# A change to a kernel

A Trainium2 kernel in Tile. Each change is traced through the code before it is run; then its result is given, and at the end why.

## The inputs

From the reference program:

~~~python
D_MODEL = 2048
BATCH = 1
SEQ = 256
DEPTH = 1
DEC_BATCH = 8
DEC_SEQ = 1
PAST_LEN = 2048
PAGE_SIZE = 128
HEAD_DIM = 64
ATT_WIDTH = D_MODEL // 2
N_Q_HEADS = ATT_WIDTH // HEAD_DIM
N_KV_HEADS = 4
GQA_GROUP = N_Q_HEADS // N_KV_HEADS
KV_WIDTH = N_KV_HEADS * HEAD_DIM
RWKV_WIDTH = D_MODEL - ATT_WIDTH
RWKV_HEADS = RWKV_WIDTH // HEAD_DIM
WINDOW = 128
BLOCK = 128
N_BUCKETS = 32
MAX_DISTANCE = 128
DECAY_LORA = 64
AAA_LORA = 64
GATE_LORA = 128
D_FF = 5504
ATT_COLS = ATT_WIDTH + 2 * KV_WIDTH
SHIFT_COLS = 3 * RWKV_WIDTH + DECAY_LORA + AAA_LORA + GATE_LORA
IN_COLS = ATT_COLS + SHIFT_COLS
RMS_EPS = 1e-5
GN_EPS = 64e-5
FFN_RES = 0.5
kernel_name = "hymba_swa_sink_rwkv7_macaron_step"
~~~

The reference program's inputs, by name, type and shape:

~~~text
x_prompt: float32 [1, 256, 2048]
x_sample: float32 [8, 1, 2048]
cache_k: float32 [1, 8, 128, 4, 64]
cache_v: float32 [1, 8, 128, 4, 64]
state_wkv: float32 [1, 8, 16, 64, 64]
state_shift: float32 [1, 8, 3328]
rel_bias: float32 [32, 16]
ffn1_norm: float32 [1, 2048]
ffn1_w_gate: float32 [1, 2048, 5504]
ffn1_w_up: float32 [1, 2048, 5504]
ffn1_w_down: float32 [1, 5504, 2048]
mix_norm: float32 [1, 2048]
w_in: float32 [1, 2048, 4864]
attn_sinks: float32 [1, 16]
shift_mu: float32 [1, 3328]
decay_w0: float32 [1, 1024]
decay_w2: float32 [1, 64, 1024]
aaa_a0: float32 [1, 1024]
aaa_a2: float32 [1, 64, 1024]
gate_g2: float32 [1, 128, 1024]
key_k: float32 [1, 1024]
key_a: float32 [1, 1024]
bonus_r_k: float32 [1, 16, 64]
ln_x_w: float32 [1, 1024]
ln_x_b: float32 [1, 1024]
w_out: float32 [1, 2048, 2048]
ffn2_norm: float32 [1, 2048]
ffn2_w_gate: float32 [1, 2048, 5504]
ffn2_w_up: float32 [1, 2048, 5504]
ffn2_w_down: float32 [1, 5504, 2048]
final_norm: float32 [2048]
~~~

## The kernel

This version passes the check below. Parts that the changes do not touch are left out, as marked.

~~~python
import math
from contextlib import ExitStack, nullcontext
import numpy as np
import concourse.bass as bass
import concourse.tile as tile
from concourse import mybir
F32 = mybir.dt.float32
F32R = mybir.dt.float32r
AF = mybir.ActivationFunctionType
ALU = mybir.AluOpType
AX = mybir.AxisListType
P = 128
NP = 256
NB = 8
T = NP + NB
D = 2048
KD = 16
FF = 5504
NF = 43
NPAIR = 8
NSH = 26
NIN = 38
HALF = (slice(0, 64), slice(64, 128))
PARTS = [8, 7, 7, 7, 7, 7]
BATCH = [2, 2, 2, 2]
CH, NRAW, NHL = 4, 6, 4
NACC, NM = 3, 5
NS, NH, NT, NLD = 53, 40, 27, 6
NGM, NKR, NUV, NTT = 10, 5, 3, 2
NSTEP = 4
DWAIT = (8, 8, 8, 4)
LOP = (8,)
PW = (2, 1, 3, 2, 2)
ALPHA = math.exp(-0.5)
LKV = 26
SEQ = [("b", i) for i in range(4)] + [("kv", i) for i in range(4)] + [("q", i) for i in range(8)]
PASS = [[0, 1, 2, 3, 4, 5], [8, 9, 10, 11, 12, 13, 14, 15], [6, 7]]
VG1, VGM, VG2, VGF = 0, 16, 32, 48
VMU, VKK, VKA, VA0, VRK, VLW, VLB, VSK, VSD = 64, 90, 98, 106, 114, 122, 130, 138, 154
NVEC = 155
CID, CBO, CCM, CTR, CMK = 0, 128, 256, 384, 512
def body(tc, I, O):
    nc = tc.nc
    V, A, G, TE, SP = nc.vector, nc.scalar, nc.gpsimd, nc.tensor, nc.sync
    cnt = [0]
    def uid(s):
        cnt[0] += 1
        return f"{s}{cnt[0]}"
    def tt(e, out, a, b, op):
        return e.tensor_tensor(out=out, in0=a, in1=b, op=op)
    def stt(out, a, s, b, op0, op1):
        return V.scalar_tensor_tensor(out=out, in0=a, scalar=s, in1=b, op0=op0, op1=op1)
    def ts(e, out, a, s1, op0, s2=None, op1=None):
        k = {} if op1 is None else dict(op1=op1)
        e.tensor_scalar(out=out, in0=a, scalar1=s1, scalar2=s2, op0=op0, **k)
    def act(out, in_, f, **k):
        return A.activation(out=out, in_=in_, func=f, **k)
    def bc(ap, shape):
        return ap.broadcast_to(list(shape))
    def mm(out, lhsT, rhs, start=True, stop=True, **k):
        TE.matmul(out, lhsT, rhs, start=start, stop=stop, **k)
    tasks = []
    def tick():
        for g in list(tasks):
            if next(g, tasks) is tasks:
                tasks.remove(g)
    def drain(only):
        while any(g in only for g in tasks):
            tick()
    def spawn(g):
        tasks.append(g)
        return g
    def pause(n):
        for _ in range(n):
            yield
    with ExitStack() as ctx:
        cp = ctx.enter_context(tc.tile_pool(name="cp", bufs=1))
        sp = ctx.enter_context(tc.tile_pool(name="sp", bufs=1))
        wp = ctx.enter_context(tc.tile_pool(name="wp", bufs=1))
        pp = ctx.enter_context(tc.tile_pool(name="pp", bufs=1, space=bass.MemoryType.PSUM))
        dp = ctx.enter_context(tc.tile_pool(name="dp", bufs=1, space=bass.MemoryType.DRAM))
        cur = [None]
        def slot(shape=(P, T), dt=F32):
            return sp.tile(list(shape), dt, tag="s", bufs=NS, name=uid("s"))
        def tmp(shape=(P, T), dt=F32):
            pool, n = cur[0]
            return pool.tile(list(shape), dt, tag="t", bufs=n, name=uid("t"))
        def acc():
            return pp.tile([P, 512], F32, tag="acc", bufs=NACC, name=uid("acc"))
        def mp():
            return pp.tile([P, 512], F32, tag="m", bufs=NM, name=uid("m"))
        def chunk(src, n, e, ahead=True):
            w = n * P
            with tc.high_priority() if ahead else nullcontext():
                raw = wp.tile([P, CH * P], F32, tag="raw", bufs=NRAW, name=uid("raw"))
                hi = wp.tile([P, CH * P], F32R, tag="hi", bufs=NHL, name=uid("hi"))
                lo = wp.tile([P, CH * P], F32R, tag="lo", bufs=NHL, name=uid("lo"))
                SP.dma_start(raw[:, :w], src)
                A.copy(hi[:, :w], raw[:, :w])
                tt(e, lo[:, :w], raw[:, :w], hi[:, :w].bitcast(F32), ALU.subtract)
            return hi, lo
        def gemm(ps, src, xs, step=None, rng=None, pool=False, ahead=True):
            n = len(xs)
            for k0 in range(0, n, CH):
                k1 = min(n, k0 + CH)
                if rng and k0 not in rng:
                    continue
                hi, lo = chunk(src[:, k0 * P:k1 * P], k1 - k0, G if pool and k0 in LOP else V, ahead)
                for k in range(k0, k1):
                    xh, xl = xs[k]
                    c = slice((k - k0) * P, (k - k0 + 1) * P)
                    mm(ps[:, :T], hi[:, c], xh, k == 0, False)
                    mm(ps[:, :T], hi[:, c], xl, False, False)
                    mm(ps[:, :T], lo[:, c], xh, False, k == n - 1)
                if step:
                    step()
        vec = cp.tile([P, NVEC], F32, name="vec")
        C = cp.tile([P, 640], F32, name="C")
        ss = cp.tile([P, NSH, NB], F32, name="ss")
        ones = cp.tile([P, P], F32, name="ones")
        G.memset(ones, 1.0)
        eps = cp.tile([P, 2], F32, name="eps")
        G.memset(eps[:, 0:1], 1e-5)
        G.memset(eps[:, 1:2], 64e-5)
        act(eps[:, 0:1], eps[:, 0:1], AF.Copy)
        def vc(i):
            return vec[:, i:i + 1]
        class Norm:
            def __init__(self, col):
                self.col, self.xs, self.sums = col, [], [[], []]
            def split(self, x, pin=False):
                g = vc(self.col + len(self.xs))
                hi, lo = slot(dt=F32R), slot(dt=F32R)
                keep = tc.keep_in_program_order if pin else lambda i: i
                keep(act(hi, x, AF.Copy, scale=g))
                keep(stt(lo, x, g, hi.bitcast(F32), ALU.mult, ALU.subtract))
                self.xs.append((hi, lo))
            def square(self, x, e=0, pin=False):
                sq = slot()
                keep = tc.keep_in_program_order if pin else lambda i: i
                if e:
                    keep(tt(V, sq, x, x, ALU.mult))
                else:
                    keep(act(sq, x, AF.Square))
                self.sums[e].append(sq)
                if len(self.sums[e]) == 3:
                    a, b, c = self.sums[e]
                    keep(tt((G, V)[e], b, b, a, ALU.add))
                    self.sums[e] = [b, c]
            def rstd(self, r):
                ps = mp()
                p = self.sums[0] + self.sums[1]
                for i, q in enumerate(p):
                    mm(ps[:, :T], ones, q, i == 0, i == len(p) - 1)
                act(r, ps[:, :T], AF.Sqrt, scale=1.0 / D, bias=eps[:, 0:1])
                V.reciprocal(r, r)
                return r
        def early(pi):
            keep = tc.keep_in_program_order
            if pi == 1:
                keep(A.dma_start(C, I["cst"]))
                keep(A.dma_start(ss, I["shs"]))
            elif pi in (2, 3):
                nm, ck = (("ks", "ck"), ("vs", "cv"))[pi - 2]
                keep(A.dma_start(O[nm][:, 0:127, :], I[ck][:, 1:128, :]))
        def ffn(nrm, xr, gu, dn, nxt, load=None):
            rstd = None
            f0 = 0
            for pi, nf in enumerate(PARTS):
                hs = [None] * nf
                late = []
                if load:
                    early(pi)
                first = load and pi == 0
                if first:
                    banks = [acc() for _ in range(NACC)] + [mp() for _ in range(NM)]
                    n0 = len(banks) // 2
                    for k in range(CH):
                        load(k)
                    for k0 in range(0, KD, CH):
                        xs = nrm.xs + [None] * (KD - len(nrm.xs))
                        for i, ps in enumerate(banks):
                            gemm(ps, gu[i // 2, i % 2], xs, rng=(k0,), ahead=False)
                            if i >= len(banks) - CH and k0 + CH < KD:
                                load(k0 + CH + i - len(banks) + CH)
                    for f in range(n0):
                        raw = [tmp(), tmp()]
                        V.tensor_copy(raw[0], banks[2 * f][:, :T])
                        A.copy(raw[1], banks[2 * f + 1][:, :T])
                        late.append((f, *raw))
                for f in range(f0 + n0 if first else f0, f0 + nf):
                    pgu = [acc(), acc()]
                    if first and f == n0:
                        sq = iter(range(KD))
                        def step():
                            for k in [x for _, x in zip(range(2), sq)]:
                                nrm.square(xr[k], k % 2, True)
                    else:
                        step = None
                    for ps, w in zip(pgu, (gu[f, 0], gu[f, 1])):
                        gemm(ps, w, nrm.xs, step)
                    last = f == f0 + nf - 1
                    if rstd is None:
                        rstd = nrm.rstd(tmp())
                    late.append((f, *(x[:, :T] for x in pgu)))
                    now = [late.pop()] + late[:(len(late) if last else 1)]
                    late = [] if last else late[1:]
                    for j, pg, pu in now:
                        E = V if last else G
                        g = tmp()
                        tt(V, g, pg, rstd, ALU.mult)
                        s = tmp()
                        act(s, g, AF.Silu)
                        u = tmp()
                        tt(V, u, pu, rstd, ALU.mult)
                        tt(E, u, u, s, ALU.mult)
                        hi, lo = tmp(dt=F32R), tmp(dt=F32R)
                        A.copy(hi, u)
                        tt(E, lo, u, hi.bitcast(F32), ALU.subtract)
                        hs[j - f0] = (hi, lo)
                if pi == len(PARTS) - 1:
                    nrm.xs = None
                for o in range(KD):
                    ps = acc()
                    gemm(ps, dn[o, :, f0 * P:(f0 + nf) * P], hs)
                    stt(xr[o], ps[:, :T], 0.5, xr[o], ALU.mult, ALU.add)
                    if pi == len(PARTS) - 1:
                        nxt(o)
                f0 += nf
        def first_ffn(n2):
            n1 = Norm(VG1)
            xr = []
            A.dma_start(vec, I["vec"])
            def load(k0):
                n1.split(xr[k0], k0 >= CH)
            def nxt(o):
                n2.split(xr[o])
                n2.square(xr[o])
                A.dma_start(xsp[o], xr[o])
            with tc.tile_pool(name="f1", bufs=1) as fp:
                cur[0] = (fp, NH)
                for q in range(4):
                    xg = fp.tile([P, 4, T], F32, tag="x", bufs=4, name=uid("x"))
                    for j in ((0, 2), (2, 4)) if q == 0 else ((0, 4),):
                        A.dma_start(xg[:, j[0]:j[1]], I["xT"][:, q * 4 + j[0]:q * 4 + j[1], :])
                    xr += [xg[:, j] for j in range(4)]
                ffn(n1, xr, I["gu1"], I["dn1"], nxt, load)
        def mixing(n2, n3):
            with tc.tile_pool(name="mx", bufs=1) as mx:
                cur[0] = (mx, NT)
                return mixing_body(mx, n2, n3)
        def mixing_body(mx, n2, n3):
            def fix(shape, name):
                return mx.tile(list(shape), F32, name=name)
            def ring(shape, tag, bufs):
                return mx.tile(list(shape), F32, tag=tag, bufs=bufs, name=uid(tag))
            def load(src, shape):
                t = ring(shape, "ld", NLD)
                SP.dma_start(t, src)
                return t
            ident, bo, cm = C[:, CID:CID + P], C[:, CBO:CBO + P], C[:, CCM:CCM + P]
            tri, msk = C[:, CTR:CTR + P], C[:, CMK:CMK + P]
            shc = fix((P, NSH, NB + 1), "shc")
            XD = fix((P, 6, NPAIR, NB), "XD")
            gdec = fix((P, NPAIR, NB), "gdec")
            bvdec = fix((P, NPAIR, NB), "bvdec")
            wc = fix((P, NPAIR, 4), "wc")
            tw = fix((65, T), "tw")
            G.memset(tw[64:65, :], 1.0)
            rs = fix((P, T), "rs")
            qd = fix((P, 2, NB, 4), "qd")
            XR = fix((P, 6, 64), "XR")
            yr = fix((P, 64), "yr")
            sa = fix((P, 64), "sa")
            yd = fix((P, 64), "yd")
            nbat = len(BATCH)
            scr = [dp.tile([BATCH[b] * 16, 1024], F32, tag=f"sa{b}", name=f"sa{b}") for b in range(nbat)]
            scr2 = [dp.tile([BATCH[b] * 16, 1024], F32, tag=f"sb{b}", name=f"sb{b}") for b in range(nbat)]
            mixed = [None] * 16
            have = [False]
            def win(t):
                ps = acc()
                gemm(ps, I["win"][t], n2.xs, tick, pool=True)
                if not have[0]:
                    n2.rstd(rs)
                    have[0] = True
                return ps
            def shifted(t, d):
                ps = win(t)
                pj = ring((P, 268), "pj", 3)
                G.memset(pj[:, 0:1], 0.0)
                with tc.high_priority():
                    tt(V, pj[:, 1:1 + T], ps[:, :T], rs, ALU.mult)
                G.tensor_copy(shc[:, t, :], pj[:, NP:NP + NB + 1])
                tt(G, d[:, :NP], pj[:, 0:NP], pj[:, 1:NP + 1], ALU.subtract)
                tt(G, d[:, NP:], ss[:, t, :], pj[:, NP + 1:NP + 1 + NB], ALU.subtract)
                stt(d, d, vc(VMU + t), pj[:, 1:1 + T], ALU.mult, ALU.add)
                return d
            la, sgl = fix((P, T), "la"), fix((P, T), "sgl")
            class Batch:
                pass
            def c4(x):
                return x[:, :NP].rearrange("p (c t) -> p c t", c=4)
            def prep(p, bt, k, xrr, xk, xv):
                lw = load(I["lw"][p], (P, 256))
                zp = mp()
                for tb in range(2):
                    mm(zp[:, tb * P:(tb + 1) * P], tw[0:65, tb * P:(tb + 1) * P], lw[0:65, 0:P])
                mm(zp[:, 256:264], lw[0:65, 0:P], tw[0:65, NP:T])
                ap = mp()
                mm(ap[:, :T], lw[64:128, P:2 * P], la[64:128, :])
                sg, a = tmp(), tmp()
                act(sg, zp[:, :T], AF.Sigmoid)
                act(a, ap[:, :T], AF.Sigmoid, bias=vc(VA0 + p))
                kk, sq = tmp(), tmp()
                act(kk, xk, AF.Copy, scale=vc(VKK + p))
                act(sq, kk, AF.Square)
                bor = tmp((P, P))
                ts(G, bor, bo, vc(VRK + p), ALU.mult)
                yield from pause(PW[0])
                nps = mp()
                mm(nps[:, :T], bo, sq)
                cps = mp()
                for tb in range(2):
                    mm(cps[:, tb * P:(tb + 1) * P], sg[:, tb * P:(tb + 1) * P], tri)
                nr = tmp()
                act(nr, nps[:, :T], AF.Sqrt)
                V.reciprocal(nr, nr)
                cv = cps[:, :NP].rearrange("p (c t) -> p c t", c=4)
                W, Wi = tmp((P, 4, 65)), tmp((P, 4, 64))
                G.memset(W[:, :, 0:1], 1.0)
                act(W[:, :, 1:65], cv, AF.Exp, scale=-ALPHA)
                act(Wi, cv, AF.Exp, scale=ALPHA)
                tc.keep_in_program_order(act(XD[:, 1, p, :], sg[:, NP:T], AF.Exp, scale=-ALPHA))
                G.tensor_copy(wc[:, p, :], W[:, :, 64])
                yield from pause(PW[1])
                b, kx, rk = tmp(), tmp(), tmp()
                stt(kk, nr, 1e12, kk, ALU.min, ALU.mult)
                tt(G, b, kk, a, ALU.mult)
                ts(V, a, a, 1.0, ALU.subtract, vc(VKA + p), ALU.mult)
                stt(kx, a, 1.0, xk, ALU.add, ALU.mult)
                tt(G, rk, xrr, kx, ALU.mult)
                yield
                BK, KR = ring((P, 4, 2, 64), "bk", 2), ring((P, 3, 4, 64), "kr", NKR)
                bt.KR[k] = KR
                stt(KR[:, 0], c4(kk), -1.0, W[:, :, 0:64], ALU.mult, ALU.mult)
                tt(G, KR[:, 1], c4(xrr), W[:, :, 1:65], ALU.mult)
                for h in range(2):
                    r = HALF[h]
                    tt(G, BK[r, :, h, :], c4(b)[r], Wi[r], ALU.mult)
                    tt(G, BK[r, :, 1 - h, :], c4(kx)[r], Wi[r], ALU.mult)
                for i, src in ((0, kk), (2, b), (3, xv), (4, kx), (5, xrr)):
                    G.tensor_copy(XD[:, i, p, :], src[:, NP:T])
                vp = mp()
                for tb in range(2):
                    TE.transpose(vp[:, tb * P:(tb + 1) * P], xv[:, tb * P:(tb + 1) * P], ident)
                for e in range(2):
                    for h in range(2):
                        A.copy(bt.UV[HALF[1 - h], e:4:2, k, HALF[h]],
                               vp[HALF[e], :256].rearrange("p (c t) -> p c t", c=2)[:, :, HALF[h]])
                yield from pause(PW[2])
                bps = mp()
                mm(bps[:, :T], bor, rk)
                bv = tmp()
                bt.bv[k] = bv
                tt(V, bv, bps[:, :T], xv, ALU.mult)
                G.tensor_copy(bvdec[:, p, :], bv[:, NP:T])
                yield
                for h in range(2):
                    r = HALF[h]
                    gp = mp()
                    for c in range(4):
                        mm(gp[:, c * P:(c + 1) * P], BK[r, c, :, :], KR[r, 0:2, c, :])
                    gm = ring((P, 4, P), "gm", NGM)
                    bt.Gm[k][h] = gm
                    tt(V, gm, gp.rearrange("p (c t) -> p c t", c=4), bc(msk.unsqueeze(1), (P, 4, P)), ALU.mult)
                    for blk in range(2):
                        x = blk * 32
                        SP.dma_start(
                            scr[bt.i].rearrange("(h b k c) (s t) -> h b k s c t", h=2, b=2, c=4, s=32)[h, blk, k],
                            gm[h * 64 + x:h * 64 + x + 32, :, x:x + 32])
                    yield
                kp = mp()
                for tb in range(2):
                    TE.transpose(kp[:, tb * P:(tb + 1) * P], KR[:, 0, 2 * tb:2 * tb + 2, :], ident)
                for e in range(2):
                    for h in range(2):
                        A.copy(KR[HALF[h], 0, e:4:2, :],
                               kp[HALF[e], :256].rearrange("p (c t) -> p c t", c=2)[:, :, HALF[h]])
                gv = mp()
                for h in range(2):
                    r, o = HALF[h], HALF[1 - h]
                    for c in range(4):
                        mm(gv[r, c * 64:c * 64 + 64], bt.Gm[k][h][o, c, 0:64], bt.UV[o, c, k, r])
                A.copy(KR[:, 2], gv[:, :256].rearrange("p (c t) -> p c t", c=4))
                for tb in range(2):
                    bp = mp()
                    for j in range(2):
                        TE.transpose(bp[:, j * P:(j + 1) * P], BK[:, 2 * tb + j, :, :], ident)
                    t = tmp((P, 2, P))
                    A.copy(t, bp[:, :256].rearrange("p (c t) -> p c t", c=2))
                    bt.BT[k].append(t)
                    yield
                bt.left -= 1
            def newbatch(i):
                bt = Batch()
                n = BATCH[i]
                bt.i, bt.n, bt.left, bt.p0 = i, n, n, sum(BATCH[:i])
                bt.KR, bt.bv = [None] * n, [None] * n
                bt.Gm = [[None, None] for _ in range(n)]
                bt.BT = [[] for _ in range(n)]
                bt.UV = ring((P, 4, n, P), "uv", NUV)
                return bt
            def chain(bt):
                n = bt.n
                while bt.left:
                    yield
                nr = n * 16
                ng = P // nr
                if ng == 3:
                    ng = 2
                nj = 32 // ng
                X = ring((ng * nr, 32, 32), "X", 1)
                Y = ring((ng * nr, nj, 32), "Xt", 1)
                for g in range(ng):
                    SP.dma_start(X[g * nr:(g + 1) * nr], scr[bt.i].rearrange("r (s t) -> r s t", s=32))
                    SP.dma_start(Y[g * nr:(g + 1) * nr],
                                 scr[bt.i].rearrange("r (j g t) -> g r j t", g=ng, t=32)[g])
                TT = ring((P, n * 4, 64), "TT", NTT)
                for h in range(2):
                    G.memset(TT[h * 64 + 32:h * 64 + 64, :, 0:32], 0.0)
                yield from pause(DWAIT[bt.i])
                for s in range(1, 31):
                    m, w = -(-s // ng), 31 - s
                    t = ring((ng * nr, m, w), "st", 2)
                    shp = (ng * nr, m, w)
                    tt(V, t, bc(X[:, s:s + 1, s + 1:], shp), bc(Y[:, :m, s:s + 1], shp), ALU.mult)
                    tt(V, Y[:, :m, s + 1:], Y[:, :m, s + 1:], t, ALU.add)
                    if s % NSTEP == 0:
                        yield
                for g in range(ng):
                    SP.dma_start(scr2[bt.i].rearrange("r (j g t) -> g r j t", g=ng, t=32)[g], Y[g * nr:(g + 1) * nr])
                yield from pause(1)
# ... lines 444 to 449 left out
                for h in range(2):
                    for blk in range(2):
                        x = h * 64 + blk * 32
                        v = TT[x:x + 32, :, blk * 32:blk * 32 + 32]
                        tt(V, v, v, bc(ident[x:x + 32, x:x + 32].unsqueeze(1), (32, n * 4, 32)), ALU.add)
                TN = ring((P, n * 4, 32), "TN", 1)
                for h in range(2):
# ... lines 457 to 459 left out
                for h in range(2):
                    for k in range(n):
                        for c in range(4):
                            j = k * 4 + c
                            mm(ps[h * 64 + 32:h * 64 + 64, j * 32:j * 32 + 32],
                               bt.Gm[k][h][h * 64:h * 64 + 32, c, 32:64], TN[h * 64:h * 64 + 32, j, :])
                zs = ring((P, n * 4, 32), "zs", 1)
                for h in range(2):
                    r = slice(h * 64 + 32, h * 64 + 64)
                    A.copy(zs[r], ps[r, :n * P].rearrange("p (c t) -> p c t", t=32))
                yield
                ps = mp()
# ... lines 472 to 475 left out
                for h in range(2):
                    r = slice(h * 64, h * 64 + 32)
                    A.copy(TT[r, :, 32:64], ps[r, :n * P].rearrange("p (c t) -> p c t", t=32))
                yield
                Ys = [slot() for _ in range(n)]
                uv = bt.UV
                W, PT = ring((P, n, 3, 64), "W", 1), ring((P, n, 3, 64), "PT", 1)
                N = ring((P, n, 4, 64), "N", 1)
                wus = [mp() for _ in range(n)]
                for k in range(n):
                    for h in range(2):
                        r = HALF[h]
                        for c in range(4):
                            mm(wus[k][r, c * P:c * P + P], TT[r, k * 4 + c, :], bt.KR[k][r, 0:3:2, c, :])
                for k in range(n):
                    v = wus[k].rearrange("p (c t) -> p c t", c=4)
                    A.copy(W[:, k], v[:, 1:4, 0:64])
                    for h in range(2):
                        V.tensor_copy(uv[HALF[h], :, k, HALF[h]], v[HALF[h], :, 64:128])
                yield
                pbs = [mp() for _ in range(n)]
                for k in range(n):
                    for h in range(2):
                        r = HALF[h]
                        for c in range(1, 4):
                            x = (c - 1) * P
                            mm(pbs[k][r, x:x + 64], W[r, k, c - 1, :], bt.BT[k][c // 2][r, c % 2, r])
                            mm(pbs[k][r, x + 64:x + P], W[r, k, c - 1, :], bt.Gm[k][h][r, c, 64:128])
                for k in range(n):
                    v = pbs[k][:, :384].rearrange("p (c t) -> p c t", c=3)
                    A.copy(PT[:, k], v[:, :, 0:64])
                    tt(V, bt.KR[k][:, 1, 1:4, :], v[:, :, 64:128], bt.KR[k][:, 1, 1:4, :], ALU.add)
                pN, pY = mp(), mp()
                for k in range(n):
                    for h in range(2):
                        r = HALF[h]
                        for c in range(4):
                            x = (k * 4 + c) * 64
                            mm(pN[r, x:x + 64], bt.BT[k][c // 2][:, c % 2, r], uv[:, c, k, r])
                for h in range(2):
                    r = HALF[h]
                    for k in range(n):
                        for c in range(4):
                            x = (k * 4 + c) * 64
                            mm(pY[r, x:x + 64], uv[:, c, k, r], bt.Gm[k][h][:, c, 64:128],
                               k + c == 0, c == 0, skip_group_check=True)
                tt(V, N, pN[:, :n * 256].rearrange("p (k c t) -> p k c t", k=n, c=4),
                   bc(wc[:, bt.p0:bt.p0 + n, :].unsqueeze(3), (P, n, 4, 64)), ALU.mult)
                yield
                S = N[:, :, 0, :]
                for c in range(1, 4):
                    ps = mp()
                    for k in range(n):
                        for h in range(2):
                            r = HALF[h]
                            mm(ps[r, k * 64:k * 64 + 64], PT[r, k, c - 1, :], S[r, k])
                    for k in range(n):
                        for h in range(2):
                            r = HALF[h]
                            x = (k * 4 + c) * 64
                            mm(pY[r, x:x + 64], S[r, k], bt.KR[k][r, 1, c, :], False, True, skip_group_check=True)
                    Z, Sn = ring((P, n, 64), "Z", 2), ring((P, n, 64), "S", 3)
                    for k in range(n):
                        stt(Z[:, k], S[:, k], wc[:, bt.p0 + k, c:c + 1], N[:, k, c, :], ALU.mult, ALU.add)
                    for k in range(n):
                        stt(Sn[:, k], ps[:, k * 64:k * 64 + 64], wc[:, bt.p0 + k, c:c + 1], Z[:, k], ALU.mult, ALU.add)
                    S = Sn
                    yield
                for k in range(n):
                    A.copy(Ys[k][:, :NP], pY[:, k * NP:(k + 1) * NP])
                for k in range(n):
                    A.dma_start(O["wkvp"][bt.p0 + k], S[:, k])
                g2s = [load(I["g2"][bt.p0 + k], (P, P)) for k in range(n)]
                gps = []
                gs = [gnorm(Ys[k][:, :NP], NP, Ys[k][:, :NP]) for k in range(n)]
                for _ in range(PW[3] + 1):
                    for g in gs:
                        next(g)
                    yield
                for k in range(n):
                    p, o = bt.p0 + k, Ys[k]
                    gp = mp()
                    mm(gp[:, :T], g2s[k], sgl)
                    stt(o[:, :NP], o[:, :NP], vc(VLW + p), bt.bv[k][:, :NP], ALU.mult, ALU.add)
                    stt(o[:, :NP], o[:, :NP], vc(VLB + p), gp[:, :NP], ALU.add, ALU.mult)
                    A.copy(gdec[:, p, :], gp[:, NP:T])
                    mixed[p] = o
                yield
            def gnorm(y, n, outp):
                yp = mp()
                mm(yp[:, :n], cm, y)
                sq = tmp()
                act(sq[:, :n], yp[:, :n], AF.Square)
                yield from pause(PW[3])
                vp = mp()
                mm(vp[:, :n], bo, sq[:, :n])
                r = tmp()
                act(r[:, :n], vp[:, :n], AF.Sqrt, scale=1.0 / 64, bias=eps[:, 1:2])
                V.reciprocal(r[:, :n], r[:, :n])
                tt(V, outp, yp[:, :n], r[:, :n], ALU.mult)
                yield
            def dec_rwkv(last):
# ... lines 578 to 580 left out
                for i in range(6):
                    for h in range(2):
                        r = HALF[h]
                        mm(ps[r, i * 64:i * 64 + 64], XD[r, i, :, :], ident[r, r])
                A.copy(XR, ps[:, :384].rearrange("p (c t) -> p c t", c=6))
                yield
                n = 4
                shp = (P, n, 64)
                def bj(i):
                    return bc(XR[:, i:i + 1, :], shp)
                for k in range(64 // n):
                    r = slice(k * n, k * n + n)
                    S = load(I["st"][:, r, :], shp)
                    t1, t2 = tmp(shp), tmp(shp)
                    tt(G, t1, S, bj(0), ALU.mult)
                    V.tensor_reduce(out=sa[:, r], in_=t1, op=ALU.add, axis=AX.X)
                    tt(V, S, S, bj(1), ALU.mult)
                    yield
                    tt(V, t2, bc(sa[:, r].unsqueeze(2), shp), bj(2), ALU.mult)
                    tt(V, S, S, t2, ALU.subtract)
                    tt(G, t1, bc(XR[:, 3, r].unsqueeze(2), shp), bj(4), ALU.mult)
                    tt(G, S, S, t1, ALU.add)
                    SP.dma_start(O["wkvs"][:, r, :], S)
                    tt(G, t2, S, bj(5), ALU.mult)
                    V.tensor_reduce(out=yr[:, r], in_=t2, op=ALU.add, axis=AX.X)
                    if k % 2:
                        yield
            def dec_out():
                ps = mp()
                for h in range(2):
                    r = HALF[h]
                    mm(ps[r, 0:64], yr[r, :], ident[r, r])
                A.copy(yd, ps[:, 0:64])
                yield
                yield from gnorm(yd, 64, yd)
                y3 = yd.rearrange("p (a b) -> p a b", a=NPAIR)
                s3 = (P, NPAIR, NB)
                tt(V, y3, y3, bc(vec[:, VLW:VLW + 8].unsqueeze(2), s3), ALU.mult)
                tt(V, y3, y3, bc(vec[:, VLB:VLB + 8].unsqueeze(2), s3), ALU.add)
                tt(V, y3, y3, bvdec, ALU.add)
            kT, vT, Vt = [None] * 2, [None] * 2, [None] * 2
            kvn = [None] * 2
            def kvtask(w, p, x):
                A.dma_start(O[("kp", "vp")[w]][p], x[:, P:NP])
                yield
                tp = mp()
                TE.transpose(tp[0:8, 256:384], x[:, NP:T], ident)
                if w:
                    for tb in range(2):
                        TE.transpose(tp[:, tb * P:(tb + 1) * P], x[:, tb * P:(tb + 1) * P], ident)
                    Vt[p] = slot((P, 2, P))
                    A.copy(Vt[p], tp[:, :256].rearrange("p (c t) -> p c t", c=2))
                if p == 0:
                    kvn[w] = tmp((8, 256))
                A.copy(kvn[w][:, p * P:(p + 1) * P], tp[0:8, 256:384])
                if p:
                    A.dma_start(O[("ks", "vs")[w]][:, 127, :], kvn[w])
            def softmax(s, mxv, sinks, n):
                nm, sm, es = (ring((P, 2), "st" + x, 6) for x in "abc")
                ts(V, nm[:, :n], mxv[:, :n], -1.0, ALU.mult)
                for j in range(n):
                    act(s[j], s[j], AF.Exp, bias=nm[:, j:j + 1], accum_out=sm[:, j:j + 1])
                act(es[:, :n], nm[:, :n], AF.Exp, bias=sinks)
                tt(V, sm[:, :n], sm[:, :n], es[:, :n], ALU.add)
                V.reciprocal(sm[:, :n], sm[:, :n])
                for j in range(n):
                    ts(V, s[j], s[j], sm[:, j:j + 1], ALU.mult)
            def attend(t, q):
                p = t // 4
                G.tensor_copy(qd[:, p, :, t % 4], q[:, NP:T])
                bs = [load(I["bias"][(2 * p + h) * 4 + t % 4], (P, 256)) for h in range(2)]
                yield
                sc = []
                for h in range(2):
                    r = HALF[h]
                    head = (2 * p + h) * 4 + t % 4
                    sps = mp()
                    mm(sps[:, 0:256], q[r, P:NP], kT[p][r, 0:NP])
                    mm(sps[:, 256:384], q[r, 0:P], kT[p][r, 0:P])
                    s1, s0 = tmp((P, 256)), tmp((P, P))
                    mxv = ring((P, 2), "mxv", 6)
                    for s, a, b, j in ((s1, sps[:, 0:256], bs[h], 0), (s0, sps[:, 256:384], bs[h][:, P:256], 1)):
                        V.tensor_tensor_reduce(out=s, in0=a, in1=b, op0=ALU.add, op1=ALU.max, scale=1.0,
                                               scalar=vc(VSK + head), accum_out=mxv[:, j:j + 1])
                    softmax([s1, s0], mxv, vc(VSK + head), 2)
                    sc.append((s1, s0))
                    yield
                yield from pause(PW[4])
                pt = []
                for s1, s0 in sc:
                    tp = mp()
                    TE.transpose(tp[:, 0:P], s0, ident)
                    TE.transpose(tp[:, P:2 * P], s1[:, 0:P], ident)
                    TE.transpose(tp[:, 2 * P:3 * P], s1[:, P:256], ident)
                    pa, pb = tmp((P, 256)), tmp((P, P))
                    A.copy(pa, tp[:, 0:256])
                    V.tensor_copy(pb, tp[:, 256:384])
                    pt.append((pa, pb))
                    yield
                op = mp()
                for h, (pa, pb) in enumerate(pt):
                    r = HALF[h]
                    mm(op[r, 0:256], Vt[p][:, 0, r], pa, True, False)
                    mm(op[r, P:256], Vt[p][:, 1, r], pb, False, True)
                o = slot()
                A.copy(o[:, :NP], op[:, :NP])
                mixed[8 + t] = o
            def dec_attend(att):
# ... lines 689 to 691 left out
                for p in range(2):
                    for b in range(NB):
                        kc = load(I["kc"][p, b], (P, P))
                        for h in range(2):
                            r = HALF[h]
                            c0 = p * 32 + b * 4
                            mm(sps[h][:, c0:c0 + 4], kc[r, :], qd[r, p, b, :])
# ... lines 699 to 701 left out
                for h in range(2):
                    A.copy(st[:, HALF[h]], sps[h][:, 0:64])
                pr = tmp((P, 2, NB, 4))
                for p in range(2):
                    tt(G, pr[:, p], qd[:, p], bc(kT[p][:, NP:T].unsqueeze(2), (P, NB, 4)), ALU.mult)
                yield
                s2 = mp()
                TE.transpose(s2[:, 0:P], st, ident)
                for h in range(2):
                    r = HALF[h]
                    mm(s2[r, P:P + 1], pr[r], ones[r, 0:1])
                bd = load(I["bd"], (P, 129))
                s = tmp((P, 129))
                mxv = ring((P, 2), "mxv", 6)
                V.tensor_tensor_reduce(out=s, in0=s2[:, 0:129], in1=bd, op0=ALU.add, op1=ALU.max, scale=1.0,
                                       scalar=vc(VSD), accum_out=mxv[:, 0:1])
# ... lines 718 to 786 left out
            def split(i):
                if i < 8:
                    tt(G, mixed[i][:, NP:T], yd[:, i * NB:i * NB + NB], gdec[:, i, :], ALU.mult)
                hi, lo = slot(dt=F32R), slot(dt=F32R)
                A.copy(hi, mixed[i])
                tt((G, V)[i % 2], lo, mixed[i], hi.bitcast(F32), ALU.subtract)
                mixed[i] = (hi, lo)
            def need(ks):
                if any(k < 8 for k in ks) and dec[0]:
                    drain(dec)
                    dec[0] = None
                    drain([spawn(dec_out())])
                return [g for i, g in enumerate(bat) if any(k // 2 == i for k in ks)] + (att if max(ks) > 7 else [])
# ... lines 800 to 817 left out
        def second_ffn(n3, xr):
            fin = Norm(VGF)
            with tc.tile_pool(name="f2", bufs=1) as fp:
                cur[0] = (fp, NH)
                yg = [None] * KD
                def nxt(o):
                    fin.square(xr[o])
                    if o == 0:
                        act(eps[:, 0:1], eps[:, 0:1], AF.Sqrt)
                        act(eps[:, 0:1], eps[:, 0:1], AF.Square)
                    if o < KD - 1:
                        yg[o] = slot()
                        act(yg[o], xr[o], AF.Copy, scale=vc(VGF + o))
                ffn(n3, xr, I["gu2"], I["dn2"], nxt)
                rstd = fin.rstd(tmp())
                for q in range(4):
                    y = fp.tile([P, 4, T], F32, tag="y", bufs=4, name=uid("y"))
# ... lines 835 to 841 left out
        xsp = [dp.tile([P, T], F32, tag=f"xsp{o}", name=f"xsp{o}") for o in range(KD)]
        n2, n3 = Norm(VGM), Norm(VG2)
        first_ffn(n2)
        second_ffn(n3, mixing(n2, n3))
OUTS = dict(yT=(P, KD, T), kp=(2, P, P), vp=(2, P, P), ks=(NB, P, 256), vs=(NB, P, 256),
            wkvp=(NPAIR, P, 64), wkvs=(P, 64, 64), sh=(P, NSH, NB + 1))
def _sources():
    att, o = 1536, []
    t = lambda s: np.arange(s, s + P)
    o += [t(att + 3072), t(att + 3200)]
    for p in range(8):
        o += [t(att + j * 1024 + p * P) for j in range(3)]
    o += [t(1024), t(1152), t(1280), t(1408)]
    for q in range(8):
        o.append(_qcols(q))
    return np.concatenate(o)
def _qcols(t):
    p, i = t // 4, t % 4
    return np.concatenate([np.arange(h * 64, h * 64 + 64) for h in (8 * p + i, 8 * p + 4 + i)])
def _buckets():
    n = np.arange(0, 129)
    large = 16 + (np.log(np.maximum(n, 1) / 16.0) / math.log(8.0) * 16).astype(np.int64)
    return np.where(n < 16, n, np.minimum(large, 31))
# ... lines 865 to 896 left out
    bk = _buckets()
# ... lines 898 to 907 left out
def unlay(o):
    y = o["yT"].transpose(2, 1, 0).reshape(T, D)
    kv = lambda x: np.ascontiguousarray(x.reshape(2, 2, 64, P).transpose(3, 0, 1, 2)).reshape(1, 1, P, 4, 64)
    wp = o["wkvp"].reshape(16, 64, 64).transpose(0, 2, 1)[None, None]
    ws = o["wkvs"].reshape(2, 8, NB, 64, 64).transpose(2, 1, 0, 3, 4).reshape(1, NB, 16, 64, 64)
    sh = np.empty((9, NSH * P), np.float32)
    sh[:, _sources()[:NSH * P] - 1536] = o["sh"].transpose(2, 1, 0).reshape(9, NSH * P)
    c = np.ascontiguousarray
    return (c(y[None, :NP]), c(y[NP:, None]), kv(o["kp"]), kv(o["vp"]), c(wp), c(sh[None, None, 0]),
            c(o["ks"].reshape(1, NB, P, 4, 64)), c(o["vs"].reshape(1, NB, P, 4, 64)), c(ws), c(sh[None, 1:]))
def kernel(**inputs):
    import concourse.bacc as bacc
    from concourse.bass_utils import run_bass_kernel_spmd
    arrays = layout({k: np.asarray(v) for k, v in inputs.items()})
    nc = bacc.Bacc("TRN2", target_bir_lowering=False, num_devices=1)
    I = {k: nc.dram_tensor("in_" + k, v.shape, mybir.dt.from_np(v.dtype), kind="ExternalInput").ap()
         for k, v in arrays.items()}
    O = {k: nc.dram_tensor("out_" + k, s, F32, kind="ExternalOutput").ap() for k, s in OUTS.items()}
    with tile.TileContext(nc, schedule_with_timeline_sim=True) as tc:
        body(tc, I, O)
    r = run_bass_kernel_spmd(nc, [{"in_" + k: v for k, v in arrays.items()}], core_ids=[0])
    return unlay({k: np.asarray(r.results[0]["out_" + k]) for k in OUTS})
~~~

## The check

Each version is built for the chip and then run in the instruction-level simulator with its race detector on. The run must end, and the outputs must be finite and agree with the reference within bounds. A version can fail by a data race, a semaphore race, a deadlock, NaN or inf, wrong values, a read of memory that it has not written, or a refusal by the build. The simulator fills memory that was never written with NaN and refuses most reads of bytes that still belong to an earlier tile. Tile gives a tile its slot at its first write; tiles of one tag take their slots in the order in which the code first writes them, while other ready work may be reordered; a deadlock over slots is found when the kernel is built.

## Change 1, to the kernel above

~~~diff
--- before.py
+++ after.py
@@ -25,11 +25,10 @@
 BATCH = [2, 2, 2, 2]
 CH, NRAW, NHL = 4, 6, 4
 NACC, NM = 3, 5
-NS, NH, NT, NLD = 53, 40, 27, 6
+NS, NH, NT, NLD = 53, 40, 25, 6
 NGM, NKR, NUV, NTT = 10, 5, 3, 2
 NSTEP = 4
 DWAIT = (8, 8, 8, 4)
-LOP = (8,)
 PW = (2, 1, 3, 2, 2)
 ALPHA = math.exp(-0.5)
 LKV = 26
@@ -99,13 +98,13 @@
                 A.copy(hi[:, :w], raw[:, :w])
                 tt(e, lo[:, :w], raw[:, :w], hi[:, :w].bitcast(F32), ALU.subtract)
             return hi, lo
-        def gemm(ps, src, xs, step=None, rng=None, pool=False, ahead=True):
+        def gemm(ps, src, xs, step=None, rng=None, ahead=True):
             n = len(xs)
             for k0 in range(0, n, CH):
                 k1 = min(n, k0 + CH)
                 if rng and k0 not in rng:
                     continue
-                hi, lo = chunk(src[:, k0 * P:k1 * P], k1 - k0, G if pool and k0 in LOP else V, ahead)
+                hi, lo = chunk(src[:, k0 * P:k1 * P], k1 - k0, V, ahead)
                 for k in range(k0, k1):
                     xh, xl = xs[k]
                     c = slice((k - k0) * P, (k - k0 + 1) * P)
@@ -268,6 +267,13 @@
             tw = fix((65, T), "tw")
             G.memset(tw[64:65, :], 1.0)
             rs = fix((P, T), "rs")
+            PJ = [fix((P, 268), f"pj{i}") for i in range(3)]
+            for pj in PJ:
+                G.memset(pj[:, 0:1], 0.0)
+            nmu = fix((P, NSH), "nmu")
+            mu = vec[:, VMU:VMU + NSH]
+            ts(V, nmu, mu, -1.0, ALU.mult, 1.0, ALU.add)
+            tt(V, ss, ss, bc(mu.unsqueeze(2), (P, NSH, NB)), ALU.mult)
             qd = fix((P, 2, NB, 4), "qd")
             XR = fix((P, 6, 64), "XR")
             yr = fix((P, 64), "yr")
@@ -280,21 +286,20 @@
             have = [False]
             def win(t):
                 ps = acc()
-                gemm(ps, I["win"][t], n2.xs, tick, pool=True)
+                gemm(ps, I["win"][t], n2.xs, tick)
                 if not have[0]:
                     n2.rstd(rs)
                     have[0] = True
                 return ps
             def shifted(t, d):
                 ps = win(t)
-                pj = ring((P, 268), "pj", 3)
-                G.memset(pj[:, 0:1], 0.0)
+                pj = PJ[t % 3]
                 with tc.high_priority():
                     tt(V, pj[:, 1:1 + T], ps[:, :T], rs, ALU.mult)
                 G.tensor_copy(shc[:, t, :], pj[:, NP:NP + NB + 1])
-                tt(G, d[:, :NP], pj[:, 0:NP], pj[:, 1:NP + 1], ALU.subtract)
-                tt(G, d[:, NP:], ss[:, t, :], pj[:, NP + 1:NP + 1 + NB], ALU.subtract)
-                stt(d, d, vc(VMU + t), pj[:, 1:1 + T], ALU.mult, ALU.add)
+                act(d[:, :NP], pj[:, 0:NP], AF.Copy, scale=vc(VMU + t))
+                A.copy(d[:, NP:], ss[:, t, :])
+                stt(d, pj[:, 1:1 + T], nmu[:, t:t + 1], d, ALU.mult, ALU.add)
                 return d
             la, sgl = fix((P, T), "la"), fix((P, T), "sgl")
             class Batch:
@@ -316,7 +321,7 @@
                 act(kk, xk, AF.Copy, scale=vc(VKK + p))
                 act(sq, kk, AF.Square)
                 bor = tmp((P, P))
-                ts(G, bor, bo, vc(VRK + p), ALU.mult)
+                act(bor, bo, AF.Copy, scale=vc(VRK + p))
                 yield from pause(PW[0])
                 nps = mp()
                 mm(nps[:, :T], bo, sq)
@@ -336,19 +341,18 @@
                 yield from pause(PW[1])
                 b, kx, rk = tmp(), tmp(), tmp()
                 stt(kk, nr, 1e12, kk, ALU.min, ALU.mult)
-                tt(G, b, kk, a, ALU.mult)
+                tt(V, b, kk, a, ALU.mult)
                 ts(V, a, a, 1.0, ALU.subtract, vc(VKA + p), ALU.mult)
                 stt(kx, a, 1.0, xk, ALU.add, ALU.mult)
-                tt(G, rk, xrr, kx, ALU.mult)
-                yield
-                BK, KR = ring((P, 4, 2, 64), "bk", 2), ring((P, 3, 4, 64), "kr", NKR)
+                tt(V, rk, xrr, kx, ALU.mult)
+                yield
+                BK, KR = ring((P, 4, 3, 64), "bk", 2), ring((P, 3, 4, 64), "kr", NKR)
                 bt.KR[k] = KR
                 stt(KR[:, 0], c4(kk), -1.0, W[:, :, 0:64], ALU.mult, ALU.mult)
-                tt(G, KR[:, 1], c4(xrr), W[:, :, 1:65], ALU.mult)
-                for h in range(2):
-                    r = HALF[h]
-                    tt(G, BK[r, :, h, :], c4(b)[r], Wi[r], ALU.mult)
-                    tt(G, BK[r, :, 1 - h, :], c4(kx)[r], Wi[r], ALU.mult)
+                tt(V, KR[:, 1], c4(xrr), W[:, :, 1:65], ALU.mult)
+                s4 = (P, 4, 2, 64)
+                tt(V, BK[:, :, 0:3:2, :], bc(c4(b).unsqueeze(2), s4), bc(Wi.unsqueeze(2), s4), ALU.mult)
+                tt(V, BK[:, :, 1, :], c4(kx), Wi, ALU.mult)
                 for i, src in ((0, kk), (2, b), (3, xv), (4, kx), (5, xrr)):
                     G.tensor_copy(XD[:, i, p, :], src[:, NP:T])
                 vp = mp()
@@ -370,7 +374,7 @@
                     r = HALF[h]
                     gp = mp()
                     for c in range(4):
-                        mm(gp[:, c * P:(c + 1) * P], BK[r, c, :, :], KR[r, 0:2, c, :])
+                        mm(gp[:, c * P:(c + 1) * P], BK[r, c, h:h + 2, :], KR[r, 0:2, c, :])
                     gm = ring((P, 4, P), "gm", NGM)
                     bt.Gm[k][h] = gm
                     tt(V, gm, gp.rearrange("p (c t) -> p c t", c=4), bc(msk.unsqueeze(1), (P, 4, P)), ALU.mult)
@@ -396,7 +400,10 @@
                 for tb in range(2):
                     bp = mp()
                     for j in range(2):
-                        TE.transpose(bp[:, j * P:(j + 1) * P], BK[:, 2 * tb + j, :, :], ident)
+                        for h in range(2):
+                            r = HALF[h]
+                            x = j * P + h * 64
+                            mm(bp[:, x:x + 64], BK[r, 2 * tb + j, h:h + 2, :], ident[r, r])
                     t = tmp((P, 2, P))
                     A.copy(t, bp[:, :256].rearrange("p (c t) -> p c t", c=2))
                     bt.BT[k].append(t)
~~~

### Trace

1. The hunks in order.
- `NT` 27 to 25: slots of tag "t" in pool `mx`; `LOP` removed.
- `gemm` loses `pool`; the `lo` subtract always runs on V.
- New fixed tiles `PJ[0..2]` (P,268) and `nmu` (P,26); `ss` scaled in place by `mu`.
- `win` drops `pool=True`. `shifted` uses `PJ[t % 3]` instead of ring "pj", with a new formula on A and V.
- `bor` moves from G to A.
- `b`, `rk`, `KR[:, 1]` move to V; `BK` grows to (P,4,3,64), written by two V ops over all partitions.
- Gram matmul reads `BK[r, c, h:h + 2, :]`.
- The full transpose into `bp` becomes two 64-row matmuls per `j`.

2. `gemm`: the same subtract on V, SBUF operands only; `win` was the only printed user of `pool=True`. Lines 718 to 786 and 800 to 817 are left out.

3. Algebra of `shifted`. Old: d = (prev − cur)·mu + cur. New: `act(d[:, :NP], pj[:, 0:NP], AF.Copy, scale=vc(VMU + t))` gives mu·prev; `A.copy(d[:, NP:], ss[:, t, :])` gives mu·ss, since `ss` was scaled once; `stt(d, pj[:, 1:1 + T], nmu, d, mult, add)` adds cur·(1−mu). `nmu` = mu·(−1)+1. The forms agree. Columns 90−64 = 26 match `NSH`. `ss` is loaded in `early(1)` in the first ffn, earlier in program order than the scaling, and its only printed reader is `shifted`. An activation Copy with a pointer scale already appears as `act(kk, xk, AF.Copy, scale=vc(VKK + p))`; operands are SBUF fp32 on all 128 partitions.

4. `PJ` reuse. t = 0, 1, 2, 3 use PJ0, PJ1, PJ2, PJ0; t = 25 uses PJ1. Column 0 is set once and later writes cover columns 1 to 264 only, so it stays zero. Reads reach column 264 (`NP + NB`), all written. `shifted` has no yield between its write and its reads, so each write-after-read on the same tile is a tracked dependency. `tc.high_priority()` alters the order among ready work only.

5. `BK` layout. Old: on half h, slot h = b·Wi and slot 1−h = kx·Wi, so half 0 is [b, kx] and half 1 is [kx, b]. New: `0:3:2` writes slots 0 and 2 with b·Wi, slot 1 with kx·Wi. h = 0 reads slots 0:2 = [b, kx]; h = 1 reads 1:3 = [kx, b]. Same content, 128 contiguous columns. All three slots are written before the first read. The broadcast operands have three free dims, as in the existing op on `N`. The Gram matmuls take a fresh `gp = mp()` per h, so the two row halves write different PSUM tiles.

6. Space. Per partition in `mx`: "t" loses 2 × 1056 B; `BK` grows 2 × (3072 − 2048) = 2048 B; `nmu` adds 104 B, padded to 128; `PJ` replaces a ring of equal size. The net is about +64 B. The total cannot be formed with the lines left out.

7. `NT` 25: does a slot deadlock follow? `prep` still takes sg, a, kk, sq, bor, nr, W, Wi, b, kx, rk, bv and two `t`, 14 tiles; `bv` and the two `t` live into `chain`. A waiting batch of two holds 6. The number of overlapping `prep` and `attend` tasks is set in lines left out, so the peak cannot be counted. A deadlock is possible but not shown.

8. Values of the new `bp` matmuls. Old: bp[m, j·128 + p] = BK[p, c, m], m over 128 columns, p over 128 partitions. New: lhsT `BK[r, c, h:h + 2, :]` is K=64, M=128; rhs `ident[r, r]` is 64×64; out[m, n] = lhsT[n, m], placed at x = j·128 + h·64. For tb = 0: (j,h) = (0,0) columns 0–63, (0,1) 64–127, (1,0) 128–191, (1,1) 192–255. Each equals the old transposed block, up to fp32 matmul rounding. Every matmul has start and stop set, with no accumulation; the PSUM page of the Trainium skill says the first-matmul flag clears bits and leaves data, so earlier blocks survive, and `A.copy(t, bp[:, :256])` reads only written columns.

9. Banks of those matmuls. `bp = mp()` is one (P,512) fp32 tile, one bank. The h = 0 matmul has operands on partitions 0–63, row tile 0; the h = 1 matmul has operands on 64–127, row tile 64. Both outputs are `bp[:, x:x + 64]`, M = 128, so all four quadrants. They are issued back to back: (0,0), (0,1), (1,0), (1,1). Is anything ordering them by completion? They share no bytes, and Tile gives two TensorE instructions on a bank queue order only. The TensorE page of the Trainium skill says matmuls on different row groups run concurrently, starting a few ns apart. The PSUM page ("PSUM — Partial Sum Buffer") says different row tiles may not access one bank at the same time, that software must synchronise them, and that two such writes into one bank × quadrant raise the collision error at four or more fp32 columns. Here there are 64 columns and no wait between the writes.

10. How does the passing code treat this case? Where both halves share a bank (`wus[k][r, ...]`, `pbs[k][r, ...]`, `ps[r, i * 64:...]`, `gv[r, ...]`), the output is sliced by `r`, so the halves land in disjoint quadrants. Where the output spans all 128 partitions, each half has its own PSUM tile: `gp` per h, `sps` per h, `sps[h]` in `dec_attend`. One case needs a check: `zp` uses operands `0:65` only and `ap` is a separate tile. The new lines are the first printed place with two different 64-row tiles on the same bank and quadrants, so the suspicion of step 9 stands.

11. Remaining engine moves. `act(bor, bo, AF.Copy, scale=...)` reads `C` and `vec` in SBUF. `tt(V, b, kk, a)` precedes `ts(V, a, a, ...)` in program order, so b still uses the unmodified a; the same-engine read after `stt(kk, ...)` is a tile dependency that Tile guards. The removed G blocks carried no explicit waits.

12. Weighing. Values, written bytes and operands check out in steps 3 to 8 and 11. The slot count (step 7) and the space (step 6) could stop the build first, but neither follows from printed lines. The bank conflict of step 9 is present on every schedule: the first `prep`, at tb = 0, issues the h = 0 and h = 1 matmuls into `bp` with only queue order between them. The forecast is a PSUM bank conflict reported as a data race, with a builder refusal of the same pair and a slot deadlock as the lesser alternatives.

Verdict before the run: it fails with a data race (chance of passing: 17 in 100).

### Result

The version failed with a data race.

~~~text
PsumBankConflict: PSUM bank conflict (core 0): PE WRITE(m2252_11278) and the earlier PE WRITE(m2252_11278) both use PSUM bank 6, partitions 0-31, and nothing orders them: the earlier instruction is PE instruction #6599 and engine PE is only synchronized with PE instructions through #6576. PSUM collision: two Tensor Engine matmuls from different row tiles (stationary operands at SBUF partitions 0 and 64, tiling mode 64x128) write the same PSUM bank quadrant (partitions 0-127 and 0-127) without ordering. The PE array runs different row tiles of one tiling mode concurrently; on trn2 this is NRT error 1004 (PSUM_COLLISION) at 4 or more fp32 columns per matmul and silently wrong sums at 1-2 columns.
Prior Instruction I-11279 :  PE Matmult out=[dt.float32@m2252_11278_set:[[512, 128], [1, 64]]] in=[dt.float32@C_70_set:[[640, 64], [1, 64]], dt.float32@bk2221_11105_set:[[768, 64], [1, 128]]] start_tensor_calc=True stop_tensor_calc=True tile_size=(64, 128) tile_position=(0, 0) 
Current Instruction I-11280 :  PE Matmult out=[dt.float32@m2252_11278_set+64:[[512, 128], [1, 64]]] in=[dt.float32@C_70_set+41024:[[640, 64], [1, 64]], dt.float32@bk2221_11105_set+49216:[[768, 64], [1, 128]]] start_tensor_calc=True stop_tensor_calc=True tile_size=(64, 128) tile_position=(64, 0) 
~~~

## Trying a fix

Step 9 found it: `m2252_11278` is `bp`, and I-11279 and I-11280 are its h = 0 and h = 1 matmuls at `tile_position` (0, 0) and (64, 0), in bank 6. A repair must give both one row tile; contracting all 128 partitions does so.

~~~diff
--- before.py
+++ after.py
@@ -404,5 +404,5 @@
                             r = HALF[h]
                             x = j * P + h * 64
-                            mm(bp[:, x:x + 64], BK[r, 2 * tb + j, h:h + 2, :], ident[r, r])
+                            mm(bp[:, x:x + 64], BK[:, 2 * tb + j, h:h + 2, :], ident[:, r])
                     t = tmp((P, 2, P))
                     A.copy(t, bp[:, :256].rearrange("p (c t) -> p c t", c=2))
~~~

Each matmul into `bp` now spans all rows, so queue order suffices. `ident[:, r]` selects the 64 partitions of half h and multiplies the others by zero; all of `BK` is written and should be finite, so the blocks keep their values. Tile counts and space are unchanged, and the build already passed with `NT` at 25. The remaining risk is a later fault that this stop hid, in left-out lines or rounding. A pass is likely. Chance of passing: 89 in 100.

The patched version passed the check.

With the matmuls into `bp` changed, the check met no further fault; the patched version was not run on a chip. One row tile for both is not the only possible repair, as the sentence "A repair must give both one row tile" has it: a PSUM tile of its own for each half would also keep the two row tiles apart. The patch cures the fault: both matmuls into `bp` contract all 128 partitions and so use one row tile. It gives up the half-height operands. The three-slot `BK`, the engine moves and `NT` 25 stay, though no run tested them alone.

## Why change 1 failed

The rule that decides the case comes from the Trainium skill, "PSUM — Partial Sum Buffer": different row tiles must not access one bank and quadrant together, and software must synchronise them. Disjoint columns and queue order do not satisfy it. Before the change, the full-height transpose of `BK` used one row tile. By the skill page and the message, 64 columns per matmul would raise the collision error 1004 on a chip (not run there).

The trace in hindsight. Step 9 decided it, and step 10 supported it from the per-half PSUM tiles `gp` and `sps`. The data race is the one that step 12 forecast. The doubts of step 6 (space) and step 7 (`NT` 25) are settled for the build: the failing version reached the simulator, so neither a refusal nor a slot deadlock occurred, and the patched version passed the whole check. The remark in step 10 on `sps[h]` in `dec_attend` rested on allocation lines left out, and steps 2, 6 and 7 could not be completed for the same reason.

To carry over. When a change splits a full-height transpose or matmul into matmuls on different row tiles, such as those whose operands start at partitions 0 and 64 here, check whether their outputs share a PSUM bank and quadrant. Disjoint columns do not help; different row tiles of one tiling mode need separate PSUM tiles, disjoint output quadrants, or a wait for the earlier matmul's completion or an explicit drain between the writes, or the matmuls must use one row tile, for example by contracting all 128 partitions.
